# A change to a kernel

A Trainium2 kernel in Tile. Each change is traced through the code before it is run; then its result is given, and at the end why.

## The inputs

From the reference program:

~~~python
D_MODEL = 1024
BATCH = 1
SEQ = 1024
DEPTH = 2
DEC_BATCH = 1
DEC_SEQ = 64
PAST_LEN = 128
CHUNK = 64
N_META = 16
N_MIXERS = 2
N_GDN_LAYERS = (DEPTH + 1) // 2
N_RWKV_LAYERS = DEPTH // 2
EPS = 1e-6
D_FF = -(-8 * D_MODEL // (3 * 256)) * 256
GDN_HEADS = 8
GDN_DK = 128
GDN_DV = 128
GDN_KDIM = GDN_HEADS * GDN_DK
GDN_VDIM = GDN_HEADS * GDN_DV
GDN_QKV = 2 * GDN_KDIM + GDN_VDIM
GDN_IN = GDN_QKV + GDN_VDIM + 2 * GDN_HEADS
CONV_W = 4
RWKV_N = 64
RWKV_HEADS = D_MODEL // RWKV_N
D_DECAY_LORA = max(32, int(round(1.8 * D_MODEL ** 0.5 / 32)) * 32)
D_AAA_LORA = max(32, int(round(1.8 * D_MODEL ** 0.5 / 32)) * 32)
D_GATE_LORA = max(32, int(round(0.6 * D_MODEL ** 0.8 / 32)) * 32)
N_MU = 6
GN_EPS = 64e-5
kernel_name = 'hybrid_gdn_rwkv7_stream_step'
_first_inputs = setup_inputs
_narrow_inputs = setup_inputs
~~~

The reference program's inputs, by name, type and shape:

~~~text
x_prompt: float32 [1, 1024, 1024]
x_sample: float32 [1, 64, 1024]
cache_gdn_conv: float32 [1, 1, 3, 3072]
state_gdn: float32 [1, 1, 8, 128, 128]
cache_rwkv_shift: float32 [1, 1, 1, 1024]
state_rwkv: float32 [1, 1, 16, 64, 64]
meta_tokens: float32 [16, 1024]
norm_mix: float32 [2, 1024]
norm_ffn: float32 [2, 1024]
norm_final: float32 [1024]
gdn_w_in: float32 [1, 1024, 4112]
gdn_conv_w: float32 [1, 4, 3072]
gdn_a_log: float32 [1, 8]
gdn_dt_bias: float32 [1, 8]
gdn_o_norm: float32 [1, 128]
gdn_w_out: float32 [1, 1024, 1024]
rwkv_mu: float32 [1, 6, 1024]
rwkv_w0: float32 [1, 1024]
rwkv_w1: float32 [1, 1024, 64]
rwkv_w2: float32 [1, 64, 1024]
rwkv_a0: float32 [1, 1024]
rwkv_a1: float32 [1, 1024, 64]
rwkv_a2: float32 [1, 64, 1024]
rwkv_g1: float32 [1, 1024, 160]
rwkv_g2: float32 [1, 160, 1024]
rwkv_k_k: float32 [1, 1024]
rwkv_k_a: float32 [1, 1024]
rwkv_r_k: float32 [1, 16, 64]
rwkv_w_r: float32 [1, 1024, 1024]
rwkv_w_k: float32 [1, 1024, 1024]
rwkv_w_v: float32 [1, 1024, 1024]
rwkv_w_o: float32 [1, 1024, 1024]
rwkv_ln_w: float32 [1, 1024]
rwkv_ln_b: float32 [1, 1024]
ffn_w_gate: float32 [2, 1024, 2816]
ffn_w_up: float32 [2, 1024, 2816]
ffn_w_down: float32 [2, 2816, 1024]
~~~

## The kernel

This version passes the check below. Parts that the changes do not touch are left out, as marked.

~~~python
import math
from contextlib import ExitStack
import concourse.bass as bass
import concourse.tile as tile
from concourse import mybir
from concourse.masks import make_identity
from concourse._compat import with_exitstack
F32 = mybir.dt.float32
F32R = mybir.dt.float32r
AF = mybir.ActivationFunctionType
ALU = mybir.AluOpType
PSUM = bass.MemoryType.PSUM
DRAM = bass.MemoryType.DRAM
P = 128
D = 1024
KT = 8
T = 1104
# ... lines 18 to 22 left out
EPS = 1e-6
FULL = [(0, 336), (336, 384), (720, 384)]
# ... lines 25 to 31 stand in the diff
    nc = tc.nc
    ins = dict(zip(_INS, aps))
# ... lines 34 to 36 left out
    def uid(s):
        _n[0] += 1
        return f"{s}{_n[0]}"
    cp = ctx.enter_context(tc.tile_pool(name="cp", bufs=1))
    wp = None
    def set_wp(es, raw, wb):
        nonlocal wp
        wp = es.enter_context(tc.tile_pool(name=uid("wp"), bufs=wb, reuse_waits="tile"))
        rawb[0] = raw
    rawb = [3]
    pp = None
    pb = {}
    def set_ps(es, **bufs):
        nonlocal pp, pb
        pb = bufs
        pp = es.enter_context(tc.tile_pool(name=uid("pp"), bufs=1, space=PSUM, reuse_waits="tile"))
    def psA():
        return pp.tile([P, 512], F32, tag="A", bufs=pb["A"], name=uid("psA"))
    def psB():
        return pp.tile([P, 512], F32, tag="B", bufs=pb["B"], name=uid("psB"))
    def psC():
        return pp.tile([P, 512], F32, tag="C", bufs=pb["C"], name=uid("psC"))
    ident = cp.tile([P, P], F32, name="ident")
# ... lines 60 to 67 left out
    def lnexp_tables():
        nc_pre = tc.keep_in_program_order(nc.scalar.preload_act_table_set("natural_log_exp_and_others"))
        return tc.issue_after(nc_pre.ins)
    def pool(es, name, bufs=1, **kw):
        return es.enter_context(tc.tile_pool(name=uid(name), bufs=bufs, reuse_waits="tile", **kw))
    def split(h, l, src):
        nc.scalar.copy(h, src)
        nc.vector.tensor_tensor(l, src, h.bitcast(F32), ALU.subtract)
    def wunit(src):
        a = src.shape[1] if len(src.shape) == 3 else 1
        raw = wp.tile([P, D], F32, tag="raw", bufs=rawb[0], name=uid("raw"))
        dst = raw.rearrange("p (a b) -> p a b", a=a) if a > 1 else raw
        nc.sync.dma_start(dst, src)
        h = wp.tile([P, KT, P], F32R, tag="wh", name=uid("wh"))
        l = wp.tile([P, KT, P], F32R, tag="wl", name=uid("wl"))
        split(h.rearrange("p a b -> p (a b)"), l.rearrange("p a b -> p (a b)"), raw)
        return h, l
    def colunit(w, c0):
        return wunit(w[:, c0:c0 + P].rearrange("(k p) c -> p k c", p=P))
    def mm3(ps, w, x, ks, n, first=True, last=True):
# ... lines 88 to 95 left out
        set_ps(es, C=1)
        pst = pool(es, "pst")
        st = pst.tile([40, P], F32, name="st")
# ... lines 99 to 101 left out
        ps = psC()
# ... lines 103 to 107 left out
    def load_x(xT, done=()):
# ... lines 109 to 137 left out
        ps = psC()
# ... lines 139 to 203 left out
        c0, n = LIVE[gi]
# ... lines 205 to 229 left out
    def weave(*gens):
        st = [[sum(o), n, q] for n, q, *o in gens]
        while st:
            s = min(st, key=lambda e: e[0] / e[1])
            s[0] += 1
            try:
                next(s[2])
            except StopIteration:
                st.remove(s)
    def upto(n, q):
        for _ in range(n):
            next(q)
            yield
    def then(*gens):
        for q in gens:
            yield from q
    def substitute(tp, a, t, ks):
        for j in range(31):
            m = 31 - j
            for eng, lo, hi, tg in ((nc.vector, 0, min(ks, j + 1), "b32u"), (nc.gpsimd, ks, j + 1, "b32w")):
                if lo < hi:
                    c = hi - lo
                    sz = max((31 - i) * ((min(ks, i + 1) - lo) if lo == 0 else i + 1 - ks) for i in range(31))
                    w = tp.tile([P, sz], F32, tag=tg, bufs=1, name=uid(tg))
                    wv = w[:, :m * c].rearrange("p (i k) -> p i k", k=c)
                    eng.tensor_tensor(wv, a[:, j + 1:, j:j + 1].to_broadcast([P, m, c]),
                                      t[:, j:j + 1, lo:hi].to_broadcast([P, m, c]), ALU.mult)
                    eng.tensor_tensor(t[:, j + 1:, lo:hi], t[:, j + 1:, lo:hi], wv, ALU.subtract)
            if j % 2:
                yield
    def base_inverse(tp, d, beta, res):
        a = tp.tile([P, 32, 32], F32, tag="b32a", bufs=1, name=uid("b32a"))
# ... lines 262 to 264 left out
        t = tp.tile([P, 32, 32], F32, tag="b32t", bufs=1, name=uid("b32t"))
        nc.gpsimd.memset(t, 0.0)
        nc.gpsimd.memset(t.rearrange("p i k -> p (i k)")[:, ::33], 1.0)
        yield from substitute(tp, a, t, KG)
        tt = tp.tile([P, 32, 32], F32, tag="b32b", bufs=1, name=uid("b32tt"))
        nc.vector.transpose(tt.rearrange("p n i -> p i n"), t)
        tn = tp.tile([P, 32, 32], F32, tag="b32a", bufs=1, name=uid("b32tn"))
# ... lines 272 to 277 stand in the diff
        rv = raw.rearrange("p (a b) -> p a b", a=KT)
        nc.vector.memset(raw, 0.0)
        nc.sync.dma_start(rv[:, :, 0:8], w_in[:, 4096:4104].rearrange("(k p) c -> p k c", p=P))
        nc.sync.dma_start(rv[:, :, 32:40], w_in[:, 4104:4112].rearrange("(k p) c -> p k c", p=P))
        wh = wp.tile([P, KT, P], F32R, tag="wh", name=uid("wh"))
        wl = wp.tile([P, KT, P], F32R, tag="wl", name=uid("wl"))
# ... lines 284 to 294 left out
            mk = gc.tile([P, 2, P], F32, name="mk")
# ... lines 296 to 364 left out
                bt = gs.tile([8, 1152], F32, name="bt")
# ... lines 366 to 457 left out
                    at = tp.tile([P, 9, P], F32, tag="at", bufs=3, name=uid("at"))
# ... lines 459 to 539 left out
                        v1 = tp.tile([P, 9, 32], F32, tag="v1", bufs=1, name=uid("v1"))
# ... lines 541 to 694 left out
    def rwkv_consts(rc):
        c = {}
        st = rc.tile([112, P], F32, name="rst")
# ... lines 698 to 713 left out
        prm = rc.tile([P, 112], F32, name="prm")
        ps = psB()
# ... lines 716 to 721 stand in the diff
        nc.sync.dma_start(dx[:, :, c0:c0 + n], xs)
        with lnexp_tables():
            r = rms(tp, xs, n)
        for k in range(KT):
# ... lines 726 to 747 stand in the diff
            ka1 = rp.tile([P, 8], F32, name="ka1")
            o = pc["rwkv_k_a"]
            nc.vector.tensor_scalar(ka1, prm[:, o:o + 8], -1.0, 1.0, ALU.mult, ALU.add)
            bd1 = rp.tile([P, P], F32, name="bd1")
            nc.gpsimd.memset(bd1, 0.0)
            nc.gpsimd.memset(bd1[0:64, 0:64], 1.0)
            nc.gpsimd.memset(bd1[64:128, 64:128], 1.0)
            ev0 = [rp.tile([P, 384], F32, name=f"ev0{i}") for i in range(2)]
            for i in range(2):
                nc.gpsimd.memset(ev0[i][:, 0:48], 0.0)
            mp = pool(es, "rm", 2)
            cnt = [0, 0, 0]
            def mix(s, g, tg, k0=0, nk=KT):
                tp, tag, w = tg
                c0, n = FULL[g]
                h = tp.tile([P, nk, w or n], F32R, tag=tag + "h", bufs=KT // nk, name=uid("mxh"))
                l = tp.tile([P, nk, w or n], F32R, tag=tag + "l", bufs=KT // nk, name=uid("mxl"))
                m = SPL - c0
                segs = [(0, n)] if m >= n else [(0, m), (m + 1, n)]
                o = pc["cache_rwkv_shift"]
                for k in range(k0, k0 + nk):
                    d = mp.tile([P, 384], F32, tag="md", name=uid("md"))
                    mu = col("rwkv_mu", s * 8 + k)
                    for a, b in segs:
                        if nk == 4 and k % MV == 0:
                            nc.vector.tensor_scalar_mul(d[:, a:b], hnp[:, k, c0 + a:c0 + b], mu)
                        else:
                            nc.scalar.mul(d[:, a:b], hnp[:, k, c0 + a:c0 + b], mu)
                    if m < n:
                        nc.gpsimd.tensor_tensor(d[:, m:m + 1], prm[:, o + k:o + k + 1], mu, ALU.mult)
                    nc.vector.scalar_tensor_tensor(d[:, :n], hnp[:, k, c0 + 1:c0 + 1 + n],
                                                   omu[:, s * 8 + k:s * 8 + k + 1], d[:, :n], ALU.mult, ALU.add)
                    split(h[:, k - k0, :n], l[:, k - k0, :n], d[:, :n])
                return h, l
            def store(ps, n, g, f, name, func=AF.Copy, bias=0.0):
# ... lines 783 to 792 left out
                else:
# ... lines 794 to 797 left out
                        e = mp.tile([P, 384], F32, tag="ev", name=uid("ev"))
                    if func == AF.Copy and f % 2:
                        nc.vector.tensor_copy(e[:, 384 - n:], ps[:, :n])
                    elif func == AF.Copy:
                        nc.scalar.copy(e[:, 384 - n:], ps[:, :n])
                    else:
                        nc.scalar.activation(e[:, 384 - n:], ps[:, :n], func, bias=bias)
                    nc.sync.dma_start(dr[name][f, :, g * 384:(g + 1) * 384], e)
            def dense(s, w, post):
                m = [None] * 3
                def prep(g):
                    m[g] = mix(s, g, (mp, f"mx{g}", 0))
                for fs in [(0, 1, 2), (3,), (4,), (5,), (6, 7)]:
                    us = [colunit(w, f * P) for f in fs]
                    if fs[0] == 0:
                        prep(0)
                    for g in range(3):
                        n = FULL[g][1]
                        for f, u in zip(fs, us):
                            ps = psA()
                            mm3(ps[:, :n], u, m[g], range(KT), n)
                            post(ps, n, g, f)
                            if f == 0 and g < 2:
                                prep(g + 1)
                            yield
            def lora(lp, tags, s, w1, w2, name, func, func2, bias):
                hid = []
                R = w1.shape[1]
                w1v = w1.rearrange("(k p) c -> p k c", p=P)
                def rep(src, nrep):
                    raw = wp.tile([P, D], F32, tag="raw", bufs=rawb[0], name=uid("raw"))
                    m = src.shape[2]
                    for i in range(nrep):
                        nc.sync.dma_start(raw.rearrange("p (k c) -> p k c", k=KT)[:, :, i * m:(i + 1) * m], src)
                    h = wp.tile([P, KT, P], F32R, tag="wh", name=uid("wh"))
# ... lines 833 to 844 stand in the diff
                        hid.append(lp.tile([P, T], F32R, tag=t, bufs=1, name=uid("hid")))
                    for g, (c0, n) in enumerate(FULL):
                        c = slice(c0, c0 + n)
                        pss = [psA() for _ in us]
# ... lines 849 to 855 left out
                        for ui, ps in enumerate(pss):
# ... lines 857 to 865 left out
                            elif ui == 0:
                                split(hid[0][:, c], hid[1][:, c], t[:, :n])
                            else:
                                hb = hid[2]
# ... lines 870 to 900 stand in the diff
                lp = pool(es2, "rl", 2)
                sv0 = [lp.tile([P, 6, 65], F32, tag=f"sv0{i}", bufs=1, name=f"sv0{i}") for i in range(2)]
                sv1 = [lp.tile([P, 6, 65], F32, tag=f"sv1{i}", bufs=1, name=f"sv1{i}") for i in range(2)]
                for i in range(2):
                    nc.gpsimd.memset(sv0[i], 0.0)
# ... lines 906 to 917 stand in the diff
            sm = tp.tile([P, 6, 65], F32, tag="sm", bufs=1, name="sm")
            nc.gpsimd.memset(sm, 1.0)
            nc.gpsimd.memset(sm[:, :, 0:1], 0.0)
            kk0 = [tp.tile([P, 384], F32, tag=f"kk0{i}", bufs=1, name=f"kk0{i}") for i in range(2)]
# ... lines 922 to 924 left out
            def tmp(tag, shape=None):
                return tp.tile(shape or [P, 384], F32, tag=tag, name=uid(tag))
            def load(tag, k, f, g):
                t = tmp(tag)
                nc.sync.dma_start(t, dr[k][f, :, g * 384:(g + 1) * 384])
                return t
            def c3(t):
                return t.rearrange("p (c t) -> p c t", t=64)
            def post_k(ps, n, g, f):
# ... lines 934 to 950 left out
                pe, pi, pq = tmp("pe"), tmp("pi"), tmp("pq")
# ... lines 952 to 955 left out
                cs = slice(g * 384, (g + 1) * 384)
                nc.sync.dma_start(dr["PQ"][f, :, cs], pq)
                nc.vector.tensor_tensor(pe, kk, pe, ALU.mult)
                nc.sync.dma_start(dr["KR"][0, f, :, cs], pe)
                bh, kh = tmp("bh"), tmp("kh")
                nc.vector.tensor_tensor(bh, A, pi, ALU.mult)
# ... lines 962 to 982 stand in the diff
                ps = psC()
                nc.tensor.transpose(ps[:8, :P], t8, ident)
                o8 = tp.tile([8, P], F32, tag="o8", bufs=1, name=f"o8{i}")
                nc.vector.tensor_copy(o8, ps[:8, :P])
                nc.sync.dma_start(dst[0, 0].rearrange("o (k p) -> (o k) p", p=P), o8)
# ... lines 988 to 1001 stand in the diff
            nc.gpsimd.memset(bd64, 0.0)
# ... lines 1003 to 1139 stand in the diff
                    for r in HR:
                        nc.tensor.matmul(ps[r, ff * 64:ff * 64 + 64], S[r, ff], ident[r, r], start=True, stop=True)
                so = tp.tile([P, 4, 64], F32, tag="so", bufs=1, name=uid("so"))
                nc.scalar.copy(so.rearrange("p f v -> p (f v)"), ps[:, :256])
                nc.sync.dma_start(dst[0, 0, 8 * hf:8 * hf + 8].rearrange("(f q) i j -> (q i) f j", q=2), so)
            def psv():
# ... lines 1146 to 1152 stand in the diff
                    for q, r in enumerate(HR):
                        nc.vector.tensor_copy(W[r, q, 0], Sk[hf][r])
                for cc in range(3):
                    c = 3 * half + cc
# ... lines 1157 to 1186 left out
                    tmp = tp.tile([P, 4, 64], F32, tag="st", name=uid("st"))
# ... lines 1188 to 1197 left out
                    for ff in range(4):
                        for q, r in enumerate(HR):
                            nc.tensor.matmul(py[r, ff], W[r, q, cc, ff], us[ff][1][r, cc], start=False, stop=ff == 3)
# ... lines 1201 to 1206 stand in the diff
                cs = slice(g * 384 + o, (g + 1) * 384)
                for ff in range(4):
                    f = 4 * hf + ff
                    bv = tp.tile([P, 384], F32, tag="lbv", bufs=2, name=uid("lbv"))
# ... lines 1211 to 1232 left out
                for mp in range(4):
                    u = wunit(w_o[512 * hf:512 * hf + 512, 256 * mp:256 * mp + 256].rearrange("(k p) c -> p k c", p=P))
                    wv = [t.rearrange("p (k m) c -> p k m c", m=2) for t in u]
                    for mm in range(2):
                        m = 2 * mp + mm
                        xt = tp.tile([P, 384], F32, tag="xt", bufs=4, name=uid("xt"))
                        nc.sync.dma_start(xt[:, :n], dr["X"][:, m, c0:c0 + n])
                        ps = psC()
                        mm3(ps[:, :n], (wv[0][:, :, mm], wv[1][:, :, mm]), yy, range(4), n)
# ... lines 1242 to 1278 stand in the diff
    dqc = cp.tile([P, 9, 8], F32, name="dqc")
    dp_ = ctx.enter_context(tc.tile_pool(name="dp", bufs=1, space=DRAM))
    dx = dp_.tile([P, KT, T], F32, name="dx")
    if "gdn" in stages:
        dr = {k: dp_.tile([9, P, 8, P], F32, name="d" + k) for k in ("KN", "VB", "KD", "QG", "TT", "QK", "SZ")}
        dr["G"] = dp_.tile([8, 1152], F32, name="dG")
        with ExitStack() as es:
# ... lines 1286 to 1288 left out
            hn, ab, k0 = [], [], []
# ... lines 1290 to 1317 left out
    xs_ = ExitStack()
# ... lines 1319 to 1335 left out
    col, prm, pc = cst
    with ExitStack() as es:
        set_ps(es, A=4, B=3, C=1)
# ... lines 1339 to 1341 left out
        elif "rwkv" in stages:
            np_ = pool(es, "nt2", 2)
            for g in range(3):
                hand_over(np_, xT, g)
# ... lines 1346 to 1352 stand in the diff
        rwkv(xfull, xs_, dx, rs_, rc, col, prm, pc)
    else:
        for c0, n in FULL:
# ... lines 1356 to 1359 left out
        set_ps(es, A=4, B=3, C=1)
        set_wp(es, 3, 3)
        xT = xq.tile([P, KT, T], F32, name="xT2")
        for c0, n in LIVE:
# ... lines 1364 to 1374 left out
_INS = ['x_prompt', 'x_sample', 'cache_gdn_conv', 'state_gdn', 'cache_rwkv_shift', 'state_rwkv', 'meta_tokens',
# ... lines 1376 to 1383 left out
def kernel(**inputs):
# ... lines 1385 to 1391 left out
    for name in _INS:
        a = _np.ascontiguousarray(inputs[name])
        arrays[f"in_{name}_dram"] = a
        args.append(nc.dram_tensor(f"in_{name}_dram", a.shape, _mybir.dt.from_np(a.dtype), kind="ExternalInput").ap())
    for i, (shape, dtype) in enumerate(_OUTS):
        dt = _mybir.dt.from_np(_np.dtype(dtype))
        args.append(nc.dram_tensor(f"out_{i}_dram", shape, dt, kind="ExternalOutput").ap())
# ... lines 1399 to 1402 left out
~~~

## The check

Each version is built for the chip and then run in the instruction-level simulator with its race detector on. The run must end, and the outputs must be finite and agree with the reference within bounds. A version can fail by a data race, a semaphore race, a deadlock, NaN or inf, wrong values, a read of memory that it has not written, or a refusal by the build. The simulator fills memory that was never written with NaN and refuses most reads of bytes that still belong to an earlier tile. Tile gives a tile its slot at its first write; tiles of one tag take their slots in the order in which the code first writes them, while other ready work may be reordered; a deadlock over slots is found when the kernel is built.

## Change 1, to the kernel above

~~~diff
--- before.py
+++ after.py
@@ -25,7 +25,7 @@
 LIVE = [(16, 320), (336, 384), (720, 384)]
 L1, L2, L3, MV = 4, 3, 5, 2
 CH, BU, GR, TA, KS, KG, LT = 32, 24, 4, 16, 4, 8, 12
-IN = 23
+IN, D1, D2, GA = 23, 28, 12, 25
 OP, HO = 8, 2
 @with_exitstack
 def tile_trunk(ctx, tc, *aps, stages=("gdn", "ffn0", "rwkv", "ffn1"), dbg=None):
@@ -272,6 +272,7 @@
         nc.vector.transpose(tn.rearrange("p n k -> p k n"), t.rearrange("p i k -> p k i"))
         res.extend((tt, tn))
         yield
+    HR = (slice(0, 64), slice(64, 128))
     def abunit():
         w_in = ins["gdn_w_in"][0]
         raw = wp.tile([P, D], F32, tag="raw", bufs=rawb[0], name=uid("raw"))
@@ -716,6 +717,38 @@
         nc.tensor.transpose(ps[:, :112], st, ident[:112, :112])
         nc.vector.tensor_copy(prm, ps[:, :112])
         return lambda k, f: prm[:, c[k] + f:c[k] + f + 1], prm, c
+    def rep2(src, nrep):
+        raw = wp.tile([P, D], F32, tag="raw", bufs=rawb[0], name=uid("raw"))
+        m = src.shape[0]
+        for i in range(nrep):
+            nc.sync.dma_start(raw[i * m:(i + 1) * m], src)
+        return raw
+    def gates(tp, dr):
+        w2 = ins["rwkv_g2"][0]
+        hid = []
+        for i in range(3):
+            t = tp.tile([P, T], F32R, tag=f"hg{i}", bufs=1, name=uid("hg"))
+            x = tp.tile([P, T], F32, tag="hx", bufs=1, name=uid("hx"))
+            nc.sync.dma_start(x, dr["HG"][i])
+            nc.scalar.copy(t, x)
+            hid.append(t)
+        raws = [rep2(w2[0:128], 1), rep2(w2[128:160], 4)]
+        h, l, h2 = (tp.tile([P, KT, P], F32R, tag=f"g2{i}", bufs=1, name=uid("g2")) for i in range(3))
+        split(h.rearrange("p a b -> p (a b)"), l.rearrange("p a b -> p (a b)"), raws[0])
+        hf = h2.rearrange("p a b -> p (a b)")
+        nc.scalar.copy(hf, raws[1])
+        nc.vector.tensor_tensor(hf[64:128], raws[1][64:128], hf[64:128].bitcast(F32), ALU.subtract)
+        terms = [(h, hid[0]), (h, hid[1]), (l, hid[0]), (h2, hid[2])]
+        yield
+        for f in range(8):
+            for g, (c0, n) in enumerate(LIVE):
+                ps = psC()
+                for i, (w, x) in enumerate(terms):
+                    nc.tensor.matmul(ps[:, :n], w[:, f], x[:, c0:c0 + n], start=i == 0, stop=i == 3)
+                o = tp.tile([P, 384], F32, tag="go", bufs=2, name=uid("go"))
+                nc.scalar.copy(o[:, :n], ps[:, :n])
+                nc.sync.dma_start(dr["GT"][f, :, (g + 1) * 384 - n:(g + 1) * 384], o[:, :n])
+                yield
     def hand_over(tp, xT, g):
         c0, n = FULL[g]
         xs = xT[:, :, c0:c0 + n]
@@ -726,22 +759,21 @@
             nc.vector.scalar_tensor_tensor(xs[:, k], xs[:, k], g_mix[1][:, k:k + 1], r[:, :n], ALU.mult, ALU.mult)
     def rwkv(hnp, xs_, dx, dr, rc, col, prm, pc):
         dr["A"] = dp_.tile([8, P, 1152], F32, name="rA")
+        dr["HG"] = dp_.tile([3, P, T], F32, name="rHG")
         dr["PQ"] = dp_.tile([8, P, 1152], F32, name="rPQ")
         dr["SW"] = dp_.tile([8, P, 18, 65], F32, name="rSW")
         plb = rc.tile([P, 8, 18], F32, name="plb")
-        with ExitStack() as es:
+        with ExitStack() as esb, ExitStack() as esx:
+            Bx = rwkv_a(hnp, col, prm, pc, plb, dr, esb, esx)
+            xs_.close()
+            with lnexp_tables():
+                rwkv_b(col, plb, dr, Bx)
+    def rwkv_a(hnp, col, prm, pc, plb, dr, esb, esx):
+        C = math.exp(-0.5)
+        with ExitStack() as es0, ExitStack() as es:
+            rp = pool(es0, "ra0")
             set_ps(es, A=5, B=1, C=2)
             set_wp(es, 2, 4)
-            rwkv_a(hnp, col, prm, pc, plb, dr)
-        xs_.close()
-        with ExitStack() as es:
-            set_ps(es, A=3, B=3, C=2)
-            with lnexp_tables():
-                rwkv_b(col, plb, dr)
-    def rwkv_a(hnp, col, prm, pc, plb, dr):
-        C = math.exp(-0.5)
-        with ExitStack() as es:
-            rp = pool(es, "ra0")
             omu = rp.tile([P, 48], F32, name="omu")
             o = pc["rwkv_mu"]
             nc.vector.tensor_scalar(omu, prm[:, o:o + 48], -1.0, 1.0, ALU.mult, ALU.add)
@@ -833,12 +865,6 @@
                     l = wp.tile([P, KT, P], F32R, tag="wl", name=uid("wl"))
                     split(h.rearrange("p a b -> p (a b)"), l.rearrange("p a b -> p (a b)"), raw)
                     return h, l
-                def rep2(src, nrep):
-                    raw = wp.tile([P, D], F32, tag="raw", bufs=rawb[0], name=uid("raw"))
-                    m = src.shape[0]
-                    for i in range(nrep):
-                        nc.sync.dma_start(raw[i * m:(i + 1) * m], src)
-                    return raw
                 def stage1():
                     us = [rep(w1v, 2)] if R == 64 else [rep(w1v[:, :, 0:128], 1), rep(w1v[:, :, 128:160], 4)]
                     for t in tags:
@@ -870,31 +896,24 @@
                                 nc.scalar.copy(hb[:, c], t[:, :n])
                                 for r in (32, 96):
                                     nc.vector.tensor_tensor(hb[r:r + 32, c], t[r:r + 32, :n], hb[r:r + 32, c].bitcast(F32), ALU.subtract)
+                        if R > 64:
+                            for i in range(3):
+                                nc.sync.dma_start(dr["HG"][i, :, c], hid[i][:, c].bitcast(F32))
                         yield
                 def stage2():
-                    if R == 64:
-                        raw = rep2(w2, 2)
-                        h = wp.tile([P, KT, P], F32R, tag="wh", name=uid("wh"))
-                        l = wp.tile([P, KT, P], F32R, tag="wl", name=uid("wl"))
-                        split(h.rearrange("p a b -> p (a b)"), l.rearrange("p a b -> p (a b)"), raw)
-                        terms = [(h, hid[0]), (l, hid[0])]
-                    else:
-                        h, l = wunit(w2[0:128])
-                        raw = rep2(w2[128:160], 4)
-                        h2 = wp.tile([P, KT, P], F32R, tag="wh", name=uid("wh"))
-                        hf = h2.rearrange("p a b -> p (a b)")
-                        nc.scalar.copy(hf, raw)
-                        nc.vector.tensor_tensor(hf[64:128], raw[64:128], hf[64:128].bitcast(F32), ALU.subtract)
-                        terms = [(h, hid[0]), (h, hid[1]), (l, hid[0]), (h2, hid[2])]
+                    raw = rep2(w2, 2)
+                    h = wp.tile([P, KT, P], F32R, tag="wh", name=uid("wh"))
+                    l = wp.tile([P, KT, P], F32R, tag="wl", name=uid("wl"))
+                    split(h.rearrange("p a b -> p (a b)"), l.rearrange("p a b -> p (a b)"), raw)
                     for f in range(8):
                         for g, (c0, n) in enumerate(FULL):
                             ps = psA()
-                            for i, (w, x) in enumerate(terms):
-                                nc.tensor.matmul(ps[:, :n], w[:, f], x[:, c0:c0 + n], start=i == 0, stop=i == len(terms) - 1)
-                            store(ps, n, g, f, name, func2, col(bias, f) if bias else 0.0)
+                            nc.tensor.matmul(ps[:, :n], h[:, f], hid[0][:, c0:c0 + n], start=True, stop=False)
+                            nc.tensor.matmul(ps[:, :n], l[:, f], hid[0][:, c0:c0 + n], start=False, stop=True)
+                            store(ps, n, g, f, name, func2, col(bias, f))
                         yield
                 return stage1(), stage2()
-            d = dense(3, ins["rwkv_w_v"][0], lambda ps, n, g, f: store(ps, n, g, f, "V"))
+            d = dense(0, ins["rwkv_w_r"][0], lambda ps, n, g, f: store(ps, n, g, f, "R"))
             for _ in range(9):
                 next(d)
             with ExitStack() as es2:
@@ -906,12 +925,11 @@
                     nc.gpsimd.memset(sv1[i], 0.0)
                 w1, w2 = lora(lp, ("hid0",), 1, ins["rwkv_w1"][0], ins["rwkv_w2"][0], "SW", AF.Tanh, AF.Sigmoid, "rwkv_w0")
                 a1, a2 = lora(lp, ("hid1",), 4, ins["rwkv_a1"][0], ins["rwkv_a2"][0], "A", AF.Copy, AF.Sigmoid, "rwkv_a0")
-                g1, g2 = lora(lp, ("hid0", "hid2", "hid3"), 5, ins["rwkv_g1"][0], ins["rwkv_g2"][0], "GT", AF.Sigmoid,
+                g1, _ = lora(lp, ("hid0", "hid2", "hid3"), 5, ins["rwkv_g1"][0], ins["rwkv_g2"][0], "GT", AF.Sigmoid,
                               AF.Copy, None)
                 weave((6, w1), (L1, upto(L1, d)))
                 weave((8, w2), (6, a1), (L2, upto(L2, d)))
                 weave((8, a2), (6, g1), (9 - L1 - L2, upto(9 - L1 - L2, d)))
-                weave((8, g2), (L3, upto(L3, d)))
             for _ in d:
                 pass
             tp = pool(es, "rk", 2)
@@ -962,21 +980,6 @@
                 nc.sync.dma_start(dr["BK"][0, f, :, cs], bh)
                 nc.vector.tensor_tensor(kh, k2, pi, ALU.mult)
                 nc.sync.dma_start(dr["BK"][1, f, :, cs], kh)
-            def post_r(ps, n, g, f):
-                o = 384 - n
-                cs = slice(g * 384, (g + 1) * 384)
-                pq, kh, V = load("pq", "PQ", f, g), tmp("kh"), load("l0", "V", f, g)
-                nc.sync.dma_start(kh, dr["BK"][1, f, :, cs])
-                rt = kk0[f % 2] if g == 0 else tmp("kk")
-                nc.vector.tensor_tensor(rt[:, o:], ps[:, :n], pq[:, o:], ALU.mult)
-                nc.sync.dma_start(dr["KR"][1, f, :, cs], rt)
-                rb = tmp("k2")
-                nc.vector.scalar_tensor_tensor(rb, rt, col("rwkv_r_k", f), kh, ALU.mult, ALU.mult)
-                pn = psC()
-                nc.tensor.matmul(pn[:, :384], bd1, rb, start=True, stop=True)
-                bv = tmp("bh")
-                nc.vector.tensor_tensor(bv, pn[:, :384], V, ALU.mult)
-                nc.sync.dma_start(dr["BV"][f, :, cs], bv)
             for i, (dst, c) in enumerate(((p_shift, SPL), (s_shift, T))):
                 t8 = tp.tile([P, 8], F32, tag="t8", bufs=1, name=f"t8{i}")
                 nc.vector.tensor_copy(t8, hnp[:, :, c])
@@ -988,14 +991,193 @@
             with lnexp_tables():
                 for _ in dense(2, ins["rwkv_w_k"][0], post_k):
                     pass
-                for _ in dense(0, ins["rwkv_w_r"][0], post_r):
-                    pass
-    def rwkv_b(col, plb, dr):
-        HR = (slice(0, 64), slice(64, 128))
+            es.close()
+            set_ps(esb, A=3, B=3, C=2)
+            Bx = batches(dr, pool(esx, "rx", 2, side="right"))
+            with ExitStack() as es:
+                set_wp(es, 2, 3)
+                mp = pool(es, "rm3", 2)
+                def post_v(ps, n, g, f):
+                    o = 384 - n
+                    cs = slice(g * 384, (g + 1) * 384)
+                    pq, kh, rt = (mp.tile([P, 384], F32, tag=t, name=uid(t)) for t in ("pq", "kh", "rt"))
+                    nc.sync.dma_start(pq, dr["PQ"][f, :, cs])
+                    nc.sync.dma_start(kh, dr["BK"][1, f, :, cs])
+                    nc.sync.dma_start(rt, dr["R"][f, :, cs])
+                    nc.vector.tensor_tensor(rt, rt, pq, ALU.mult)
+                    nc.sync.dma_start(dr["KR"][1, f, :, cs], rt)
+                    nc.vector.scalar_tensor_tensor(kh, rt, col("rwkv_r_k", f), kh, ALU.mult, ALU.mult)
+                    pn = psC()
+                    nc.tensor.matmul(pn[:, :384], bd1, kh, start=True, stop=True)
+                    e = ev0[f % 2] if g == 0 else mp.tile([P, 384], F32, tag="ev", name=uid("ev"))
+                    nc.scalar.copy(e[:, o:], ps[:, :n])
+                    nc.sync.dma_start(dr["V"][f, :, cs], e)
+                    nc.vector.tensor_tensor(pq, pn[:, :384], e, ALU.mult)
+                    nc.sync.dma_start(dr["BV"][f, :, cs], pq)
+                d = dense(3, ins["rwkv_w_v"][0], post_v)
+                for _ in range(4):
+                    next(d)
+                Bx.temps(flat(hnp.rearrange("p a b -> p (a b)")))
+                weave((8, upto(8, d)), (D1, then(Bx.grams(0), Bx.inverse(0))))
+                weave((12, d), (D2, Bx.build(0, 0)))
+            return Bx
+    class flat:
+        def __init__(self, ap):
+            self.ap, self.end, self.slots = ap, 0, {}
+        def tile(self, shape, dtype, tag, bufs, name):
+            n = math.prod(shape[1:])
+            if tag not in self.slots:
+                self.slots[tag] = [self.end, 0]
+                self.end += n * bufs
+            s = self.slots[tag]
+            o = s[0] + s[1] % bufs * n
+            s[1] += 1
+            ax = "abc"[:len(shape) - 1]
+            return self.ap[:, o:o + n].rearrange(f"p ({' '.join(ax)}) -> p {' '.join(ax)}", **dict(zip(ax[1:], shape[2:])))
+    class batches:
+        def __init__(self, dr, tp):
+            self.tp, self.ty, self.b = tp, None, {}
+            self.dr = dr
+            mk = self.mk = self.one([P, 2, 64], "rmk")
+            nc.gpsimd.memset(mk, 1.0)
+            for r in HR:
+                for i, op in enumerate((ALU.is_gt, ALU.is_ge)):
+                    nc.gpsimd.affine_select(mk[r, i], mk[r, i], pattern=[[1, 64]], compare_op=op, fill=0.0,
+                                            base=0, channel_multiplier=-1)
+            self.mkb = mk.unsqueeze(1).to_broadcast([P, 3, 2, 64])
+            self.ttf = [self.one([P, 24, 64], "ttf0")]
+            nc.gpsimd.memset(self.ttf[0], 0.0)
+        def one(self, shape, name):
+            return self.tp.tile(shape, F32, tag=name, bufs=1, name=name)
+        def temps(self, tm):
+            self.tm = tm
+            self.dp = tm.tile([P, 32, 32], F32, tag="rdp", bufs=1, name=uid("rdp"))
+            nc.gpsimd.memset(self.dp[:, 24:32], 0.0)
+        def second(self, tp):
+            self.ty = tp
+            self.temps(tp)
+            self.ttf.append(tp.tile([P, 24, 64], F32, tag="ttf1", bufs=1, name="ttf1"))
+            nc.gpsimd.memset(self.ttf[1], 0.0)
+        def at(self, i):
+            return self.b.setdefault(i, {"W": [None, None], "u": [[], []], "y": [None, None]})
+        def grams(self, i):
+            g, hf, B, tp = i // 2, i % 2, self.at(i), self.tm
+            at = B["at"] = tp.tile([P, 24, 64], F32, tag=f"at{i % 2}", bufs=1, name=uid("at"))
+            cs = slice(g * 384, g * 384 + 384)
+            for ff in range(4):
+                f = 4 * hf + ff
+                b1 = tp.tile([P, 384], F32, tag="b1", bufs=1, name=uid("b1"))
+                k1 = tp.tile([P, 384], F32, tag="k1", bufs=1, name=uid("k1"))
+                nc.sync.dma_start(b1, self.dr["BK"][0, f, :, cs])
+                nc.sync.dma_start(k1, self.dr["KR"][0, f, :, cs])
+                ps = psB()
+                for j in range(6):
+                    c = slice(64 * j, 64 * j + 64)
+                    for r in HR:
+                        nc.tensor.matmul(ps[r, c], b1[r, c], k1[r, c], start=True, stop=True)
+                nc.scalar.copy(at[:, 6 * ff:6 * ff + 6], ps[:, :384].rearrange("p (c t) -> p c t", t=64))
+                yield
+        def build(self, i, half):
+            g, hf, B, tp, mk, mkb = i // 2, i % 2, self.at(i), self.tm, self.mk, self.mkb
+            z = (2 * i + half) % 3
+            tz = self.ty if z else self.tp
+            cs = slice(g * 384 + 192 * half, g * 384 + 192 * half + 192)
+            W = B["W"][half] = tz.tile([P, 2, 3, 4, 64], F32, tag=f"W{z}", bufs=1, name=uid("W"))
+            for ff in range(4):
+                f = 4 * hf + ff
+                kb = tz.tile([P, 2, 2, 192], F32, tag=f"kb{z}", bufs=4, name=uid("kb"))
+                mb = tz.tile([P, 3, 64], F32, tag=f"mb{z}", bufs=4, name=uid("mb"))
+                bt = tz.tile([P, 3, 128], F32, tag=f"bt{z}", bufs=4, name=uid("bt"))
+                B["u"][half].append((kb, mb, bt))
+                bk = tp.tile([P, 3, 2, 64], F32, tag="bk", bufs=3, name=uid("bk"))
+                V = tp.tile([P, 192], F32, tag="V", bufs=2, name=uid("V"))
+                for q, r in enumerate(HR):
+                    for a in range(2):
+                        nc.sync.dma_start(bk[r, :, a ^ q], self.dr["BK"][a, f, r, cs].rearrange("p (c t) -> p c t", t=64))
+                for q, r in enumerate(HR):
+                    nc.sync.dma_start(kb[r, q], self.dr["KR"][:, f, r, cs].rearrange("a p c -> p a c"))
+                nc.sync.dma_start(V, self.dr["V"][f, :, cs])
+                pt = [psB(), psB()]
+                pg = [p[:, :384].rearrange("p (c a t) -> p c a t", a=2, t=64) for p in pt]
+                for j in range(3):
+                    c = slice(64 * j, 64 * j + 64)
+                    for q, r in enumerate(HR):
+                        nc.tensor.matmul(pg[q][r, j, 1], bk[r, j, q], kb[r, q, 1, c], start=True, stop=True)
+                    for q, r in enumerate(HR):
+                        nc.tensor.matmul(pg[q][HR[1 - q], j], bk[r, j, 1 - q], kb[r, q, :, c], start=True, stop=True)
+                for q, r in enumerate(HR):
+                    o = HR[1 - q]
+                    nc.vector.tensor_tensor(mb[r], pg[q][r, :, 1], mk[r, 1:2].to_broadcast([64, 3, 64]), ALU.mult)
+                    nc.vector.tensor_tensor(kb[o, q].rearrange("p a (c t) -> p c a t", t=64), pg[q][o], mkb[o], ALU.mult)
+                yield
+                pt = psB()
+                v = pt[:, :384].rearrange("p (c n) -> p c n", n=128)
+                for j in range(3):
+                    for a in range(2):
+                        nc.tensor.matmul(v[HR[a], j], bk[:, j, a], ident, start=True, stop=True)
+                nc.scalar.copy(bt, v)
+                yield
+                ps = psB()
+                for j in range(3):
+                    c = slice(64 * j, 64 * j + 64)
+                    for q, r in enumerate(HR):
+                        nc.tensor.matmul(ps[HR[1 - q], c], V[:, c], ident[:, r], start=True, stop=True)
+                for q in range(2):
+                    o = HR[1 - q]
+                    nc.scalar.copy(W[o, q, :, ff], ps[o, :192].rearrange("p (c t) -> p c t", t=64))
+                yield
+        def inverse(self, i):
+            B, tp, dp = self.at(i), self.tm, self.dp
+            ttf, at = self.ttf[i % 2], B["at"]
+            for b in range(4):
+                r = slice(32 * b, 32 * b + 32)
+                o = 32 * (b % 2)
+                (nc.scalar.copy if b % 2 else nc.vector.tensor_copy)(dp[r, 0:24], at[r, :, o:o + 32])
+            yield
+            a = tp.tile([P, 32, 32], F32, tag="b32a", bufs=1, name=uid("b32a"))
+            nc.vector.transpose(a.rearrange("p i j -> p (i j)"), dp.rearrange("p n i -> p i n"))
+            t = tp.tile([P, 32, 32], F32, tag="b32t", bufs=1, name=uid("b32t"))
+            nc.gpsimd.memset(t, 0.0)
+            nc.gpsimd.memset(t.rearrange("p i k -> p (i k)")[:, ::33], 1.0)
+            yield from substitute(tp, a, t, KS)
+            tt = tp.tile([P, 32, 32], F32, tag="b32b", bufs=1, name=uid("b32tt"))
+            nc.vector.transpose(tt.rearrange("p n i -> p i n"), t)
+            yield
+            tn = tp.tile([P, 32, 32], F32, tag="b32a", bufs=1, name=uid("b32tn"))
+            nc.vector.transpose(tn.rearrange("p n k -> p k n"), t.rearrange("p i k -> p k i"))
+            yield
+            for b in range(4):
+                r = slice(32 * b, 32 * b + 32)
+                o = 32 * (b % 2)
+                (nc.scalar.copy if b % 2 else nc.vector.tensor_copy)(ttf[r, :, o:o + 32], tt[r, 0:24])
+            for nb in range(2):
+                ps = psB()
+                pv = ps[:, :384].rearrange("p (w c) -> p w c", c=32)
+                for j in range(12):
+                    n = 12 * nb + j
+                    for r in (0, 64):
+                        nc.tensor.matmul(pv[r + 32:r + 64, j], at[r:r + 32, n, 32:64], tn[r:r + 32, n],
+                                         start=True, stop=True)
+                v1 = tp.tile([P, 12, 32], F32, tag="v1", bufs=1, name=uid("v1"))
+                for r in (32, 96):
+                    nc.scalar.copy(v1[r:r + 32], pv[r:r + 32])
+                yield
+                ps = psB()
+                pv = ps[:, :384].rearrange("p (w c) -> p w c", c=32)
+                for j in range(12):
+                    n = 12 * nb + j
+                    for r in (0, 64):
+                        nc.tensor.matmul(pv[r:r + 32, j], v1[r + 32:r + 64, j], tt[r + 32:r + 64, n],
+                                         start=True, stop=True)
+                for r in (0, 64):
+                    nc.scalar.mul(ttf[r:r + 32, 12 * nb:12 * nb + 12, 32:64], pv[r:r + 32], -1.0)
+                yield
+    def rwkv_b(col, plb, dr, Bx):
         w_o = ins["rwkv_w_o"][0]
         with ExitStack() as es:
             set_wp(es, 2, 1)
             tp = pool(es, "rb", 2)
+            Bx.second(tp)
             def one(shape, name):
                 return tp.tile(shape, F32, tag=name, bufs=1, name=name)
             bd64, cen = one([P, P], "bd64"), one([P, P], "cen")
@@ -1003,137 +1185,19 @@
             nc.gpsimd.memset(bd64[0:64, 0:64], 1.0 / 64)
             nc.gpsimd.memset(bd64[64:128, 64:128], 1.0 / 64)
             nc.vector.tensor_tensor(cen, ident, bd64, ALU.subtract)
-            mk = one([P, 2, 64], "rmk")
-            nc.gpsimd.memset(mk, 1.0)
-            for r in HR:
-                for i, op in enumerate((ALU.is_gt, ALU.is_ge)):
-                    nc.gpsimd.affine_select(mk[r, i], mk[r, i], pattern=[[1, 64]], compare_op=op, fill=0.0,
-                                            base=0, channel_multiplier=-1)
-            mkb = mk.unsqueeze(1).to_broadcast([P, 3, 2, 64])
             gne = one([P, 1], "gne")
             nc.vector.memset(gne, 64e-5)
-            ttfs = [one([P, 24, 64], f"ttf{i}") for i in range(2)]
-            dp = one([P, 32, 32], "rdp")
             Sk = [one([P, 4, 64], f"Sk{i}") for i in range(2)]
             for i in range(2):
-                nc.gpsimd.memset(ttfs[i], 0.0)
                 nc.gpsimd.memset(Sk[i], 0.0)
-            nc.gpsimd.memset(dp[:, 24:32], 0.0)
             ss = one([P, 8, 64], "ss")
-            sst = tp.tile([P, 8, 64], F32, tag="b32a", bufs=1, name="sst")
+            sst = Bx.tm.tile([P, 8, 64], F32, tag="b32a", bufs=1, name="sst")
             nc.sync.dma_start(sst, ins["state_rwkv"][0, 0].rearrange("(f q) i j -> (q i) f j", q=2))
             ps = psB()
             for f in range(8):
                 for r in HR:
                     nc.tensor.matmul(ps[r, f * 64:f * 64 + 64], sst[r, f], ident[r, r], start=True, stop=True)
             nc.scalar.copy(ss.rearrange("p f v -> p (f v)"), ps)
-            def grams(g, hf, B):
-                at = B["at"] = tp.tile([P, 24, 64], F32, tag="at", name=uid("at"))
-                cs = slice(g * 384, g * 384 + 384)
-                for ff in range(4):
-                    f = 4 * hf + ff
-                    b1 = tp.tile([P, 384], F32, tag="b1", bufs=1, name=uid("b1"))
-                    k1 = tp.tile([P, 384], F32, tag="k1", bufs=1, name=uid("k1"))
-                    nc.sync.dma_start(b1, dr["BK"][0, f, :, cs])
-                    nc.sync.dma_start(k1, dr["KR"][0, f, :, cs])
-                    ps = psB()
-                    for i in range(6):
-                        c = slice(64 * i, 64 * i + 64)
-                        for r in HR:
-                            nc.tensor.matmul(ps[r, c], b1[r, c], k1[r, c], start=True, stop=True)
-                    nc.scalar.copy(at[:, 6 * ff:6 * ff + 6], ps[:, :384].rearrange("p (c t) -> p c t", t=64))
-                    yield
-            def build(g, hf, half, B):
-                cs = slice(g * 384 + 192 * half, g * 384 + 192 * half + 192)
-                W = B["W"][half] = tp.tile([P, 2, 3, 4, 64], F32, tag="W", bufs=3, name=uid("W"))
-                for ff in range(4):
-                    f = 4 * hf + ff
-                    kb = tp.tile([P, 2, 2, 192], F32, tag="kb", bufs=12, name=uid("kb"))
-                    mb = tp.tile([P, 3, 64], F32, tag="mb", bufs=12, name=uid("mb"))
-                    bt = tp.tile([P, 3, 128], F32, tag="bt", bufs=12, name=uid("bt"))
-                    B["u"][half].append((kb, mb, bt))
-                    bk = tp.tile([P, 3, 2, 64], F32, tag="bk", bufs=3, name=uid("bk"))
-                    V = tp.tile([P, 192], F32, tag="V", bufs=2, name=uid("V"))
-                    for q, r in enumerate(HR):
-                        for a in range(2):
-                            nc.sync.dma_start(bk[r, :, a ^ q], dr["BK"][a, f, r, cs].rearrange("p (c t) -> p c t", t=64))
-                    for q, r in enumerate(HR):
-                        nc.sync.dma_start(kb[r, q], dr["KR"][:, f, r, cs].rearrange("a p c -> p a c"))
-                    nc.sync.dma_start(V, dr["V"][f, :, cs])
-                    pt = [psB(), psB()]
-                    pg = [p[:, :384].rearrange("p (c a t) -> p c a t", a=2, t=64) for p in pt]
-                    for i in range(3):
-                        c = slice(64 * i, 64 * i + 64)
-                        for q, r in enumerate(HR):
-                            nc.tensor.matmul(pg[q][r, i, 1], bk[r, i, q], kb[r, q, 1, c], start=True, stop=True)
-                        for q, r in enumerate(HR):
-                            nc.tensor.matmul(pg[q][HR[1 - q], i], bk[r, i, 1 - q], kb[r, q, :, c], start=True, stop=True)
-                    for q, r in enumerate(HR):
-                        o = HR[1 - q]
-                        nc.vector.tensor_tensor(mb[r], pg[q][r, :, 1], mk[r, 1:2].to_broadcast([64, 3, 64]), ALU.mult)
-                        nc.vector.tensor_tensor(kb[o, q].rearrange("p a (c t) -> p c a t", t=64), pg[q][o], mkb[o], ALU.mult)
-                    yield
-                    pt = psB()
-                    v = pt[:, :384].rearrange("p (c n) -> p c n", n=128)
-                    for i in range(3):
-                        for a in range(2):
-                            nc.tensor.matmul(v[HR[a], i], bk[:, i, a], ident, start=True, stop=True)
-                    nc.scalar.copy(bt, v)
-                    yield
-                    ps = psB()
-                    for i in range(3):
-                        c = slice(64 * i, 64 * i + 64)
-                        for q, r in enumerate(HR):
-                            nc.tensor.matmul(ps[HR[1 - q], c], V[:, c], ident[:, r], start=True, stop=True)
-                    for q in range(2):
-                        o = HR[1 - q]
-                        nc.scalar.copy(W[o, q, :, ff], ps[o, :192].rearrange("p (c t) -> p c t", t=64))
-                    yield
-            def inverse(i, B):
-                ttf, at = ttfs[i % 2], B["at"]
-                for b in range(4):
-                    r = slice(32 * b, 32 * b + 32)
-                    o = 32 * (b % 2)
-                    (nc.scalar.copy if b % 2 else nc.vector.tensor_copy)(dp[r, 0:24], at[r, :, o:o + 32])
-                yield
-                a = tp.tile([P, 32, 32], F32, tag="b32a", bufs=1, name=uid("b32a"))
-                nc.vector.transpose(a.rearrange("p i j -> p (i j)"), dp.rearrange("p n i -> p i n"))
-                t = tp.tile([P, 32, 32], F32, tag="b32t", bufs=1, name=uid("b32t"))
-                nc.gpsimd.memset(t, 0.0)
-                nc.gpsimd.memset(t.rearrange("p i k -> p (i k)")[:, ::33], 1.0)
-                yield from substitute(tp, a, t, KS)
-                tt = tp.tile([P, 32, 32], F32, tag="b32b", bufs=1, name=uid("b32tt"))
-                nc.vector.transpose(tt.rearrange("p n i -> p i n"), t)
-                yield
-                tn = tp.tile([P, 32, 32], F32, tag="b32a", bufs=1, name=uid("b32tn"))
-                nc.vector.transpose(tn.rearrange("p n k -> p k n"), t.rearrange("p i k -> p k i"))
-                yield
-                for b in range(4):
-                    r = slice(32 * b, 32 * b + 32)
-                    o = 32 * (b % 2)
-                    (nc.scalar.copy if b % 2 else nc.vector.tensor_copy)(ttf[r, :, o:o + 32], tt[r, 0:24])
-                for nb in range(2):
-                    ps = psB()
-                    pv = ps[:, :384].rearrange("p (w c) -> p w c", c=32)
-                    for i in range(12):
-                        n = 12 * nb + i
-                        for r in (0, 64):
-                            nc.tensor.matmul(pv[r + 32:r + 64, i], at[r:r + 32, n, 32:64], tn[r:r + 32, n],
-                                             start=True, stop=True)
-                    v1 = tp.tile([P, 12, 32], F32, tag="v1", bufs=1, name=uid("v1"))
-                    for r in (32, 96):
-                        nc.scalar.copy(v1[r:r + 32], pv[r:r + 32])
-                    yield
-                    ps = psB()
-                    pv = ps[:, :384].rearrange("p (w c) -> p w c", c=32)
-                    for i in range(12):
-                        n = 12 * nb + i
-                        for r in (0, 64):
-                            nc.tensor.matmul(pv[r:r + 32, i], v1[r + 32:r + 64, i], tt[r + 32:r + 64, n],
-                                             start=True, stop=True)
-                    for r in (0, 64):
-                        nc.scalar.mul(ttf[r:r + 32, 12 * nb:12 * nb + 12, 32:64], pv[r:r + 32], -1.0)
-                    yield
             def put_state(S, hf, dst):
                 ps = psA()
                 for ff in range(4):
@@ -1146,7 +1210,7 @@
                 return psA()[:, :256].rearrange("p (f v) -> p f v", v=64)
             def chain(i, g, hf, B, half):
                 ysb = B["y"][half] = tp.tile([P, 4, 3, 64], F32, tag="ysb", bufs=3, name=uid("ysb"))
-                ttf = ttfs[i % 2]
+                ttf = Bx.ttf[i % 2]
                 W = B["W"][half]
                 us = B["u"][half]
                 if half == 0:
@@ -1201,6 +1265,7 @@
                     nc.scalar.copy(ysb[:, :, cc], py)
                     yield
             def tail(g, hf, B):
+                tp = tpt[0]
                 yy = [tp.tile([P, 4, 384], F32R, tag=t, bufs=1, name=uid(t)) for t in ("yh", "yl")]
                 n = LIVE[g][1]
                 o = 384 - n
@@ -1242,37 +1307,28 @@
                         nc.vector.tensor_tensor(xt[:, :n], xt[:, :n], ps[:, :n], ALU.add)
                         nc.sync.dma_start(dr["X"][:, m, c0:c0 + n], xt[:, :n])
                         yield
-            def then(*gens):
-                for q in gens:
-                    yield from q
-            def weave(*gens):
-                st = [[0, n, q] for n, q in gens]
-                while st:
-                    s = min(st, key=lambda e: e[0] / e[1])
-                    s[0] += 1
-                    try:
-                        next(s[2])
-                    except StopIteration:
-                        st.remove(s)
-            def batch():
-                return {"W": [None, None], "u": [[], []], "y": [None, None]}
             seq = [(g, hf) for g in range(3) for hf in range(2)]
-            Bs = [batch() for _ in seq]
-            def build2(i):
-                return then(build(*seq[i], 0, Bs[i]), build(*seq[i], 1, Bs[i]))
-            weave((4, grams(*seq[0], Bs[0])))
-            weave((24, build2(0)), (23, inverse(0, Bs[0])), (4, grams(*seq[1], Bs[1])))
-            done = None
+            tpt = []
             for i, (g, hf) in enumerate(seq):
-                gens = [(CH, then(chain(i, g, hf, Bs[i], 0), chain(i, g, hf, Bs[i], 1)))]
-                if i < 5:
-                    gens += [(BU, build2(i + 1)), (IN, inverse(i + 1, Bs[i + 1]))]
+                Bi = Bx.at(i)
+                gens = [(CH, then(chain(i, g, hf, Bi, 0), chain(i, g, hf, Bi, 1)))]
+                if i == 0:
+                    gens += [(BU + BU // 2, then(Bx.build(0, 1), Bx.build(1, 0), Bx.build(1, 1))),
+                             (IN + 4, then(Bx.grams(1), Bx.inverse(1)))]
+                elif i < 5:
+                    gens += [(BU, then(Bx.build(i + 1, 0), Bx.build(i + 1, 1))), (IN, Bx.inverse(i + 1))]
                 if i < 4:
-                    gens.append((GR, grams(*seq[i + 2], Bs[i + 2])))
-                if done:
+                    gens.append((GR, Bx.grams(i + 2)))
+                if i == 0:
+                    es2 = ExitStack()
+                    gens.append((GA, gates(pool(es2, "rg", 2), dr)))
+                else:
                     gens.append((TA, done))
                 weave(*gens)
-                done = tail(g, hf, Bs[i])
+                if i == 0:
+                    es2.close()
+                    tpt.append(pool(es, "rt", 2))
+                done = tail(g, hf, Bi)
             for _ in done:
                 pass
     gkeep = cp.tile([P, 81], F32, name="gkeep")
@@ -1346,7 +1402,7 @@
     if dbg and "x" in dbg:
         nc.sync.dma_start(dbg["x"], xT)
     if "rwkv" in stages:
-        rs_ = {k: dp_.tile([8, P, 1152], F32, name="r" + k) for k in ("V", "GT", "BV")}
+        rs_ = {k: dp_.tile([8, P, 1152], F32, name="r" + k) for k in ("V", "GT", "BV", "R")}
         for k in ("KR", "BK"):
             rs_[k] = dp_.tile([2, 8, P, 1152], F32, name="r" + k)
         rs_["X"] = dx
~~~

### Trace

1. Hunks in order.
- Constants `D1, D2, GA` are added, and `HR` moves to trunk scope.
- `rep2` moves out. New `gates` has SBUF tags `hg0..2`, `hx`, `g20..2`, `go`, and PSUM tag C.
- `rwkv` adds DRAM tile `HG` and the stacks `esb`, `esx`. `rwkv_a` puts `rp` on `es0`.
- `lora` writes `HG`; its stage 2 loses the R=160 branch. The first dense now makes `R`, and `g2` is not run.
- `post_r` goes. After `es.close()` come PSUM A3/B3/C2, pool `rx` on the right, `post_v`, and `flat` over `hnp`.
- Class `batches` has tags `W{z}`, `kb{z}`, `mb{z}`, `bt{z}`, `at{i%2}`. `rwkv_b` gets `rg`, then `rt`.
- DRAM name `R` is added.

2. When is `hnp` free to become scratch? In `dense`, `prep(0)` precedes the first yield. The (g=0, f=0) trip issues `prep(1)` and yields (1), f=1 and f=2 yield (2, 3), and (g=1, f=0) issues `prep(2)` and yields (4). `for _ in range(4): next(d)` stops exactly there. The `t8` copies were traced earlier. All later writes go through views of the same tile, so its access history orders them after the mix reads.

3. Does `flat` overflow? `hnp` is read at column T=1104, so a row holds at least 1105 columns: 8×1105 = 8840 floats. Tags: rdp 1024, at0 1536, b1 384, k1 384, b32a 1024, b32t 1024, b32b 1024, v1 384, bk 3×384=1152, V 2×192=384. For KS=4, b32u peaks at 28×4=112 and b32w at 14×14=196. The sum is 8628, which fits. `[P, sz]` becomes `p (a) -> p a`, and the 4-D `bk` takes b=2, c=64. Every caller passes tag, bufs and name by keyword.

4. Can a batch-0 product die with `xs_.close()`? Both weaves run to exhaustion first. at0 is read only by `inverse(0)` in the printed lines. ttf0, W0, kb0, mb0 and bt0 come from `self.tp`, which is `rx`, since z=(0+0)%3=0. `second` then resets `tm` and `dp` and memsets `dp[:, 24:32]` before any later `inverse` starts. These bodies are generators that read `self.tm` at their first `next`.

5. Is DRAM written before it is read? `grams(0)` needs BK[0] and KR[0], both from `post_k`, which has finished. `build(0, 0)` needs KR[1] and V for f=0..3, g=0. After 4+8=12 yields of `d`, the first three features are done (9) and f=3 has had g=0,1,2 (10 to 12). The second weave starts there, so every tile it reads has a traced writer.

6. `post_v` padding at g=0: `R` comes from `store` with a 384-wide tile. Some of `store` is left out, but it already served "V" through the same general path. The old code kept zeros in `kk0`; now rt = R × pq over the full width. `ev0` has `[:, 0:48]` zeroed and the whole `pq` tile was stored by `post_k`, so the pad is zero times a value that should be finite. `ev0`, `bd1` and `omu` live in `rp` on `es0`, which `es.close()` leaves open. V again uses `ev0[f % 2]` with its pad intact. `mix` reads `mp` through the closure and so gets the new `rm3` pool.

7. `gates` operands. HG[i] is written for all three FULL groups, before the `yield` of each group, and `g1` is exhausted in its weave. The reload copies through ScalarE into F32R, and the values were already F32R-rounded, so nothing changes. h2 rows 64:128 carry the low part as before. For g=0, n=320: source tokens 16..336, destination columns 64..384. `tail` uses o=384-320=64, the same columns. `GA` = 1+24 = 25 yields. `tail(0)` is first advanced in weave 1, after `gates` has ended, and `tpt` is filled by then.

8. The slot ring. z for (0,0),(0,1),(1,0),(1,1) is 0,1,2,0. In weave 0 the builds take 36 steps: (0,1) ends at 1/3, and (1,1) starts at 2/3. Chain half 1 begins near 1/2, so `B["W"][1]` and its four units exist, and half 0 has been traced before slot 0 is asked for again. For i=2: chains hold 1 and 2, builds take 0 and then 1, the second starting at about 1/2, the point at which half 0 is done. For i=4: chains 2 and 0, builds 1 and 2. This equals the former ring of three (W 3, units 12), so no new wait cycle appears. at1/at0 alternate: `grams(3)` overwrites at1 in weave 1, after `inverse(1)` ended in weave 0.

9. PSUM: 5+1+2 and 3+3+2 are both 8 banks. The first pool closes in `es.close()` before `set_ps(esb, ...)`. New generators hold no PSUM tile across a yield; `build` takes two B of three and consumes both before yielding. GpSimd touches only SBUF.

10. Pool nesting: on the left, `rp` closes before `xs_`; `rx` is on the other side and outlives both. Whether `xs_` itself sits on the left is in left-out lines; if it were on the right, its close would be out of order. `rg` closes before `rt` opens, both above `rb`.

11. Space, dense-V phase: hnp 35360, wp 32768, rm3 86016 (mx 70656, md 3072, pq/kh/rt 9216, ev 3072), rx 34304, rp about 3.8K, rc about 1.5K; about 194K bytes before the rest of `cp`, under about 212,800. Phase b, weave 0: wp 16384, rx 34304, the visible rb tags about 116K, rg 33024, near 200K plus unseen chain tags, `rc` and `cp`. The total cannot be formed. The old pool held these tags together with the tail's (yh/yl 12288, xt 6144, lbv 3072 and unseen ones), which now trade places with rg.

12. Name scope: methods reach `HR`, `psB`, `ident`, `substitute` as closures, while `then` and `weave` exist at trunk level. Rebinding `es` is harmless, because the outer `with` exits its own object, already emptied.

13. Weighing: no printed line yields a certain fault. The riskiest new access is scratch written over `hnp` while `d` still runs, closed by `for _ in range(4): next(d)` after the third `prep`, with 8628 of 8840 floats used. What remains is a build refusal over phase-b space or the side on which `xs_` lies. The forecast is a pass.

Verdict before the run: it passes the check (chance of passing: 77 in 100).

### Result

The version passed the check.

## Why change 1 passed

A near version deadlocked:

~~~text
DeadlockException: Deadlock detected!
Tile wh2751_17065 (needed by I-17067, InstTensorCopy from kernel.py::74) is waiting for a slot of tag 'wh' of pool 'wp2491' (bufs=4); all of that tag's slots are held by wh2688_16757, wh2696_16780, wh2699_16789, wh2748_17059.
Tile raw2813_17519 (needed by I-17520, InstDMACopy from kernel.py::80) is waiting for a slot of tag 'raw' of pool 'wp2491' (bufs=2); all of that tag's slots are held by raw2750_17063, raw2810_17513.
If the tiles on a line above must be live at the same time, raise bufs= for their tag or give some of them another tag.
  line 1437, in kernel: with _tile.TileContext(nc) as tc:
~~~

From that version to this one (the hunks that bear on the fault; 10 others are left out):

~~~diff
--- before.py
+++ after.py
@@ -931,5 +930,5 @@
                 weave((6, w1), (L1, upto(L1, d)))
                 weave((8, w2), (6, a1), (L2, upto(L2, d)))
-                weave((8, a2), (6, g1), (L3, upto(L3, d)))
+                weave((8, a2), (6, g1), (9 - L1 - L2, upto(9 - L1 - L2, d)))
             for _ in d:
                 pass
~~~

The easiest place to break was the wp pool of `set_wp(es, 2, 4)`, which has four `wh` slots. Removing `g2` drops the fourth lora weave and its `L3` dense steps; in the third, the dense, now R, still runs with `a2` and `g1`, on a line that the change leaves as it was. `weave((8, a2), (6, g1), (9 - L1 - L2, upto(9 - L1 - L2, d)))` adds only 2 dense steps. With 9+4+3 already taken, `d` stands at 18, which is the end of f=5. The peak is then one `a2` unit, two `g1` units and one dense unit: four.

The near version wrote `upto(L3, d)`, five steps, and so ran to 21. Step 19 opens the pair (6, 7) and asks for five. Its message fits: a `wh` tile waits in the bufs=4 pool. By name order, wh2688 is likely `a2`'s, wh2696 and wh2699 `g1`'s two, and wh2748 and wh2751 units 6 and 7. Later `a2` products likely could not free a slot, because psA tiles of one tag are first written in code order and one for unit 7 stood ahead. raw2750, likely unit 7's source, then kept a `raw` slot.

The deciding rule, first writes in code order within a tag, comes from the settled Tile rules; the slot shortage comes from the message.

Also needed is scratch over `hnp` after the fourth dense step, when all three `prep` calls are traced, within 8628 of 8840 floats.

On a chip. No chip run of this version is shown, and a pass in the simulator leaves that open.

The trace in hindsight. The forecast was right. Steps 2, 3 and 5 carry the `hnp` reuse: the third `prep` comes before yield 4, the floats sum to 8628, and 12 dense steps finish f=0 to 3. Step 8 counted the W, kb, mb and bt ring, but no step counted `wh` slots in the lora weave, where the near version deadlocked, so the pass was reached with that risk unexamined. Steps 6, 10 and 11 leaned on left-out lines (part of `store`, the side of `xs_`, the phase-b space total); the pass settles those doubts for the build and simulator. How long `g1` holds its two units also depends on left-out lines; the message shows both still held.

To carry over. When a stage is removed from a weave and a multi-unit generator's step count changes, find which step opens its next group of weight tiles and count all units live there against the tag's bufs.
